# A change to a kernel

A Trainium2 kernel in raw Bass. Each change is traced through the code before it is run; then its result is given, and at the end why.

## The inputs

From the reference program:

~~~python
D_MODEL = 2048
BATCH = 1
SEQ = 256
DEPTH = 1
A_HEADS = 16
A_KV_HEADS = 4
A_HEAD_DIM = 64
A_GROUP = A_HEADS // A_KV_HEADS
WINDOW = 128
A_BLOCK = 128
A_Q_WIDTH = A_HEADS * A_HEAD_DIM
A_KV_WIDTH = A_KV_HEADS * A_HEAD_DIM
N_BUCKETS = 32
MAX_DISTANCE = 128
B_HEADS = 4
B_KEY_DIM = 128
B_VAL_DIM = 256
B_QK_WIDTH = B_HEADS * B_KEY_DIM
B_V_WIDTH = B_HEADS * B_VAL_DIM
B_GATE_RANK = 16
B_GATE_TAU = 16.0
B_CHUNK = 64
D_FF = -(-(8 * D_MODEL) // (3 * 256)) * 256
EPS = 1e-6
NEG_INF = -1e30
IN_SPLITS = (A_Q_WIDTH, A_KV_WIDTH, A_KV_WIDTH,
             B_QK_WIDTH, B_QK_WIDTH, B_V_WIDTH, B_GATE_RANK, B_V_WIDTH,
             D_MODEL, D_MODEL)
IN_WIDTH = sum(IN_SPLITS)
CHUNK = 64
Q_BLOCK = 128
ROPE_THETA = 500000.0
N_MEM = 256
MLA_HEADS = 8
MLA_NOPE = 128
MLA_ROPE = 64
MLA_V = 128
MLA_Q_LORA = 512
MLA_KV_LORA = 256
DSA_HEADS = 8
DSA_HEAD_DIM = 128
DSA_ROT = DSA_HEAD_DIM // 4
IDX_HEADS = 16
IDX_DIM = 64
IDX_ROT = IDX_DIM // 4
TOPK_MAX = 256
X_HEADS = 4
def setup_inputs(seed=0):
    out = dict(first_inputs(seed))
    for name, value in second_inputs(seed + 1).items():
        if name != "x":
            out[name + "_2"] = value
    return out
def setup_inputs(seed=0):
    import zlib
    import numpy as np
    out = dict(_drawn_inputs(seed))
    spreads = {}
    factors = {'sinks': 4.952,
     'gla_norm_g': 3.458,
     'g_cq_2': 8.0,
     'g_ckv_2': 8.0,
     'g_cross_2': 8.0,
     'g_mem_2': 8.0,
     'g_mlp_2': 9.563,
     'g_final_2': 7.934}
    for name, (base, spread) in spreads.items():
        noise = np.random.default_rng([zlib.crc32(name.encode()), seed]).standard_normal(out[name].shape)
        drawn = base * np.exp(spread * noise) if base else spread * noise
        out[name] = __import__('jax').numpy.asarray(drawn.astype(out[name].dtype))
    for name, factor in factors.items():
        out[name] = (out[name] * factor).astype(out[name].dtype)
    return out
~~~

## The kernel

This version passes the check below. Parts that the changes do not touch are left out, as marked.

~~~python
from contextlib import ExitStack
import numpy as np
import concourse.bass as bass
from concourse import mybir
F32 = mybir.dt.float32
F32R = mybir.dt.float32r
I32 = mybir.dt.int32
ALU = mybir.AluOpType
ACT = mybir.ActivationFunctionType
X = mybir.AxisListType.X
P = 128
SEQ, D = 256, 2048
NT = SEQ // P
DC = D // P
EPS = 1e-6
NEG = -1e30
RING = 4
LEAD = RING - 1
CK = 2
COLS = 512
# ... lines 21 to 24 left out
M_HEADS, M_NOPE, M_ROPE, M_VAL = 8, 128, 64, 128
# ... lines 26 to 30 left out
PI_BELOW = float(np.nextafter(np.float32(np.pi), np.float32(0)))
ROUND = 1.5 * 2.0 ** 23
C_HEADS, C_DIM = 4, 128
D_FF1, D_FF2 = 5632, 8192
# ... lines 35 to 40 stand in the diff
    plain = (0, 4, 5, 6, 7)
    for x in PLAN:
        if x == "S":
            s += 1
# ... lines 45 to 50 left out
PAIRS = pair_tiles()
SEVEN_AT = [i for i, x in enumerate(PAIRS) if x[2] == 0]
APART = [SEVEN_AT[q] + h for q in OWN_PLACE for h in range(2)]
# ... lines 54 to 77 left out
    half = M_ROPE // 2
# ... lines 79 to 83 left out
    seen = (dist >= 0) & (dist < 128)
# ... lines 85 to 90 left out
TRANSPOSES = {
# ... lines 92 to 125 left out
for name, src, i0 in (("glu6", "hb0", 20), ("glu5", "hb0", 0), ("relu5", "hb0", 16), ("relu6", "hb1", 20),
                      ("relu3", "hb0", 0), ("relu4", "hb1", 4)):
# ... lines 128 to 132 left out
    for kind, heads in (("A", A_HEADS), ("M", M_HEADS), ("S", S_HEADS), ("C", C_HEADS)):
# ... lines 134 to 140 left out
def attention_slots(kind):
    a, n = GROUP0[kind], NGROUPS[kind]
    slots = []
    for j in range(n + 2):
        slot = [("scores", a + j)] if j < n else []
# ... lines 146 to 153 left out
def make_block(w, k0, kc, c0, n, lhs, l0, evac, arg=0, needs=(), turn=0):
    return dict(w=w, k0=k0, kc=kc, c0=c0, n=n, lhs=lhs, l0=l0, evac=evac, arg=arg, needs=needs, norm=NORM_OF.get(w), ahead=0, turn=turn)
def tiles_in(b):
    return -(-b["kc"] // CK)
# ... lines 158 to 163 stand in the diff
    out, slots, n = [], list(slots), 0
    for s in dense:
        out.append(s)
        if s[0] == "tile":
            n += 1
            if n % every == 0 and slots:
                out += slots.pop(0)
    for s in slots:
        out += s
    return out
# ... lines 174 to 177 left out
def into_norm(n, blocks, turns):
    out = []
    for j, b in enumerate(blocks):
        if b is None:
            continue
        steps = [("tile", b, k) for k in range(tiles_in(b))] + [("evac", b, (0, 1))]
        out += after_tiles(steps, {k: both(f"u{i}") for (jj, k), i in turns.items() if jj == j}) + pieces_of_norm(n, j)
    return out
def out_of_norm(n, first, whole=None):
    tiles = [("tile", first, k) for k in range(whole or tiles_in(first))]
# ... lines 188 to 190 left out
def schedule():
    S = []
    w = lambda c0, n, evac, arg=0, needs=(): block_steps("w_in", 0, DC, c0, n, "xT", 0, evac, arg, needs)
    T = lambda j, t: ("T", f"x{j}", t)
    ssq = lambda n, j: [("ssq", n, j, t) for t in range(NT)]
    roots = lambda n: [("rstd", n, t) for t in range(NT)]
    first = w(0, 512, "qkva", 0, {0: "x0a", 1: "x0b", 2: "x1", 4: "x2", 6: "x3"})
    part = lambda k, t: ("part", first[0][1], k, t)
# ... lines 199 to 207 left out
    for c0, n, skip in ((0, 384, G_RANK), (384, 320, 0), (704, 320, 0)):
# ... lines 209 to 227 left out
    merged = tuple(f"merged{j}" for j in range(4))
    blocks = [make_block("w_out", 0, DC, 512 * j, 512, "xT", 0, "add", 512 * j, () if j else merged) for j in range(4)]
    sums_ = into_norm(2, blocks, {(3, 2): 0, (3, 4): 1, (3, 6): 2})
# ... lines 231 to 238 stand in the diff
    S += [("x_sums",)] + weave(up(0), [[], [("angles",)], [], [], [("x_split",)]], 1) + [("swiglu_up", 0, 6)]
    S += down("w_ffn_down", 0, 0, "glu6")
    S += [("swiglu_up", 5, 6), ("gain", 3), ("gain", 4)]
    blocks = [make_block("w_ffn_down", 24, 20, 512 * j, 512, "hT", 0, "add", 512 * j, () if j else hidden_needs("glu5", 5), 4)
              for j in range(4)]
    sums_ = into_norm(3, blocks, {(3, 2): 0, (3, 4): 1, (3, 6): 2})
# ... lines 245 to 276 left out
    steps = into_norm(5, [make_block("w_out_2", 8, 8, 512 * j, 512, "xT", 8, "add", 512 * j, () if j else ("s0", "s1"))
                          for j in range(4)], {(2, 1): 0, (2, 3): 1, (3, 2): 2})
# ... lines 279 to 293 left out
    S += [("T", "co1", 1), ("tile", o[0], 1), ("evac", o[0], (0, 1))] + pieces_of_norm(6, 0)
# ... lines 295 to 306 left out
    last = make_block("w_down_2", 48, 16, 1536, 512, "hT", 0, "add", 1536, (), 8)
# ... lines 308 to 312 left out
    return number(S)
def hidden_needs(name, n):
    return (None,) * (n - 1) + (name,)
# ... lines 316 to 323 stand in the diff
        at = dict(c, nth=seen.get(kind, 0))
        seen[kind] = at["nth"] + 1
        if kind in ("tile", "part"):
# ... lines 327 to 333 left out
            at["last"] = k == tiles_in(b) - 1
            c["lead"] += kind == "tile"
            if ts == (0,):
                at["tile"] += ahead
                ahead += 1
            else:
                ahead -= kind == "part"
                c["tile"] += 1
# ... lines 342 to 349 stand in the diff
            what = s[1]["evac"]
            at["root"] = wrote.get(("root", 1))
            for t in s[2]:
                wrote[what, s[1]["arg"], t] = c["block"]
# ... lines 354 to 364 left out
        elif kind in ("rstd", "c_root", "gla_root"):
# ... lines 366 to 372 left out
        elif kind in UNIT_STEPS:
# ... lines 374 to 389 left out
        elif kind in ("swiglu_up", "relu2_up"):
# ... lines 391 to 393 left out
            assert c["lead"] == c["tile"] + LEAD
            apart |= {c["tile"] + 16 * r + k for r in range(n) for k in APART}
            c["tile"] += 16 * n
            c["lead"] += 16 * n
            c["block"] += 2 * n
            c["unit"] += per * n
# ... lines 400 to 405 stand in the diff
            assert c["tile"] % RING == 0
        out.append((s, at))
    landed, seen = [], [0] * RING
# ... lines 409 to 417 stand in the diff
            return ctx.enter_context(nc.semaphore(name))
        base = (nc.sbuf_base + 63) // 64 * 64
        top = [base]
# ... lines 421 to 429 left out
        sums = put("sums", [P, 9, NT, 4])
# ... lines 431 to 433 left out
        w_hi = put("w_hi", [P, RING, CK, COLS], F32R)
        w_lo = put("w_lo", [P, RING, CK, COLS], F32R)
        xT = (put("xT_hi", [P, DC, SEQ], F32R), put("xT_lo", [P, DC, SEQ], F32R))
        X0 = top[0]
        x_sb = put("x_sb", [P, NT, D])
        ARENA = top[0]
        K = 1024
        def arena(name, shape, at, dt=F32):
            return put(name, shape, dt, at=ARENA + int(at * K))
# ... lines 443 to 450 left out
        SH = 52
        bias = arena("bias", [P, A_HEADS, SEQ], SH)
        still = arena("still", [P, COLS], SH, F32R)
# ... lines 454 to 456 left out
        p1 = arena("p1", [P, 2, 2, 258], SH + 40.25)
# ... lines 458 to 475 left out
        hT = (arena("hT_hi", [P, 24, SEQ], 0, F32R), arena("hT_lo", [P, 24, SEQ], 24, F32R))
        hb = arena("hb", [P, 2, NT, 512], 48)
        sil = arena("sil", [P, NT, 512], 56)
        s_raw = arena("s_raw", [P, 2, CK, COLS], 90)
        b_sum = arena("b_sum", [P, 4, COLS], 66)
        b_sum_hi = arena("b_sum_hi", [P, 4, COLS], 74, F32R)
# ... lines 482 to 487 stand in the diff
        gain = arena("gain", [P, D], 96)
        gain4 = arena("gain4", [P, D], 80)
        idx = arena("idx", [P, NT, 1104], 0)
        iqT = (arena("iqT_hi", [P, I_HEADS // 2, SEQ], 9, F32R), arena("iqT_lo", [P, I_HEADS // 2, SEQ], 17, F32R))
# ... lines 492 to 527 left out
        bank = [ctx.enter_context(nc.psum_tensor(f"unit{i}", [P, 512], F32)) for i in range(2)]
        psS = ctx.enter_context(nc.psum_tensor("psS", [P, 2, 256], F32))
        psO = ctx.enter_context(nc.psum_tensor("psO", [P, 2, 256], F32))
        keep_bias = nc.dram_tensor("keep_bias", [A_HEADS, C_BIASW], F32, kind="Internal")
        w_landed = [sem(f"w_landed{i}") for i in range(RING)]
        s_landed = [sem(f"s_landed{b}") for b in range(2)]
        hi_split = sem("hi_split")
        lo_split = sem("lo_split")
        tile_done = sem("tile_done")
# ... lines 537 to 560 left out
        squares = sem("squares")
        gained = sem("gained")
# ... lines 563 to 576 left out
        silu_done, relu_done, p1_copied = sem("silu_done"), sem("relu_done"), sem("p1_copied")
        x_summed, a_hi_split, a_lo_split = sem("x_summed"), sem("a_hi_split"), sem("a_lo_split")
        b_summed, b_hi_split = sem("b_summed"), sem("b_hi_split")
        b_lo_split, shared_read, seven_done = sem("b_lo_split"), sem("shared_read"), sem("seven_done")
# ... lines 581 to 591 left out
        def block_read(eng, b, t):
            eng.wait_ge(acc_free[b % 2][t], b // 2 + 1)
# ... lines 594 to 599 left out
        def units_read(eng, n):
            for i in range(2):
                if n >= i:
                    eng.wait_ge(unit_free[i], (n - i) // 2 + 1)
# ... lines 604 to 612 left out
        for s, at in SCHEDULE:
            if s[0] == "evac":
                BLOCK[s[1]["evac"], s[1]["arg"]] = at["block"]
        BUF = dict(qkva=qkva, gla=gla, glow=glow, idx=idx, c=c_sb, mq=mq, mkv=mkv, dsa=dsa, cqo=cqo)
# ... lines 617 to 668 left out
        def left(b, nth, t):
            what, arg, n, ac = b["evac"], b["arg"], b["n"], acc[nth % 2][t]
            to = BUF[what][:, t, arg:arg + n]
# ... lines 672 to 678 left out
        def outputs(kind, t, h, dv):
            to = {"A": qkva, "M": mout, "S": dsa, "C": cqo}[kind]
# ... lines 681 to 684 left out
        def loop_of(s):
            return s[0] == "swiglu_up", (s[2] if s[0] == "swiglu_up" else s[2] // 2) - 1
        def halves_of(pos):
            return [(q, h) for q, at_ in enumerate(SEVEN_AT) for h in range(2) if pos == at_ - 2 + h]
# ... lines 689 to 699 stand in the diff
            return (s_raw[:] if q in OWN_PLACE else w_raw[:, k:k + 2]).rearrange("p b c n -> p (b c) n")
        def whole(glu, b, t):
            return sil[:, t, :] if glu and b == 0 else hb[:, b, t, :]
        ident = cst[:, C_IDENT:C_IDENT + P]
        block = ctx.enter_context(nc.Block())
        @block.sync
        def _(sp):
            tok = lambda a: a.rearrange("(t p) d -> p t d", p=P)
            sp.dma_start(x_sb[:, 0, 0:256], t_in["x"][0, 0:P, 0:256]).then_inc(x0a_in[0], 16)
            def x_columns(a, b, landed):
                sp.dma_start(x_sb[:, :, a:b], tok(t_in["x"][0])[:, :, a:b]).then_inc(landed, 16)
            def tile(slot, free, src, kc, n):
                if free is not None:
                    sp.wait_ge(lo_split, free)
                sp.dma_start(w_raw[:, slot, 0:kc, 0:n], src.rearrange("(c p) n -> p c n", p=P)).then_inc(w_landed[slot], 16)
            for s, at in SCHEDULE:
                i = at["tile"]
                if s[0] == "tile" or s[0] == "part" and s[3] == 0:
# ... lines 718 to 721 left out
                    elif 2 <= i < 5:
                        x_columns(512 * (i - 1), 512 * i, x_in[i - 1])
                    r = (b["k0"] + k * CK) * P
                    tile(i % RING, i - RING + 1 if i >= RING else None,
# ... lines 726 to 731 stand in the diff
                        for k in FETCHES:
                            b, pair, _ = PAIRS[k]
                            row = slice(2 * pair * P, (2 * pair + 2) * P)
                            if glu:
# ... lines 736 to 738 left out
                            if k not in APART and k != 8:
                                sp.wait_ge(lo_split, i + k - RING + 1 + r * 16)
                            sp.dma_start(raw(k)[0], src.rearrange("(c p) n -> p c n", p=P)).then_inc(
# ... lines 742 to 747 left out
                elif s[0] == "store":
                    _, n, j, t = s
# ... lines 750 to 754 left out
        def _(pool):
            steps = [0]
            def after(ins):
                steps[0] += 1
                ins.then_inc(pool_step, 1)
                pool.wait_ge(pool_step, steps[0])
# ... lines 761 to 776 left out
            def rotate(which, t):
                v, half = heads_view(which, t)
# ... lines 779 to 785 left out
                for dst, a, b in zip(tmp, (x1, x2, x2, x1), (cos, sin, cos, sin)):
                    last = pool.tensor_tensor(dst, a, b, ALU.mult)
                after(last)
                pool.tensor_tensor(x1, tmp[0], tmp[1], ALU.subtract)
# ... lines 790 to 800 stand in the diff
                if s[0] == "ssq" and s[1:] == (1, 0, 0):
                    pool.wait_ge(tile_done, 3)
                    pool.dma_start(relb[0:32, :], t_in["rel_bias"]).then_inc(small_in, 16)
                    pool.dma_start(gup[0:G_RANK, :], t_in["w_gate_up"]).then_inc(small_in, 16)
                    pool.dma_start(gup[G_RANK:G_RANK + 1, :], t_in["b_gate"]).then_inc(small_in, 16)
                    rows(glag[:], t_in["gla_norm_g"][0], small_in)
                    rows(sinks_b[:], t_in["sinks"][0], small_in)
                    for t in range(NT):
                        pool.dma_start(pos_i[:, t:t + 1], t_in["positions_2"][0, t * P:(t + 1) * P].unsqueeze(1)).then_inc(small_in, 16)
# ... lines 810 to 823 left out
                elif s[0] == "gained":
                    _, n, j, t = s
# ... lines 826 to 882 left out
                elif s[0] == "evac" and s[1]["evac"] == "merge":
                    j = s[1]["arg"] // 512
                    for t in range(NT):
# ... lines 886 to 888 left out
                        pool.tensor_tensor(sigA[:, t, c], sigA[:, t, c], sigB[:, t, c], ALU.add).then_inc(
# ... lines 890 to 893 left out
                elif s[0] == "gain_mem":
                    j = s[1]
                    c = slice(512 * j, 512 * j + 512)
                    pool.wait_ge(mem_in[j], 16)
                    pool.wait_ge(gain_mem_in, 16)
                    for t in range(NT):
# ... lines 900 to 920 stand in the diff
                elif s[0] == "c_squares":
                    pool.wait_ge(x_normed, 8)
                    rows(gcq[:, 0:512], t_in["g_cq_2"][0], gcq_in)
                    rows(gcq[:, 512:768], t_in["g_ckv_2"][0], gcq_in)
# ... lines 925 to 929 left out
                elif s[0] == "rope":
                    which = s[1]
                    blocks = {"idx": [("idx", 368 * j) for j in range(3)], "kr": [("c", 416)],
# ... lines 933 to 939 left out
        def _(act):
            act.dma_start(cst[:, C_IDENT:C_IDENT + P], t_in["const"][:, C_IDENT:C_IDENT + P]).then_inc(ident_in, 16)
            act.dma_start(gain_rows[:], t_in["norm_mix_g"][0].rearrange("(c p) -> c p", p=P)).then_inc(gain_rows_in, 16)
            act.dma_start(x_sb[:, 1, 0:256], t_in["x"][0, P:2 * P, 0:256]).then_inc(x0a_in[1], 16)
            def split_hi(i, slot, uses, free, kc=CK, n=COLS):
                act.wait_ge(w_landed[slot], uses)
                if free is not None:
# ... lines 947 to 953 stand in the diff
            def hidden_hi(c, t, unit):
# ... lines 955 to 972 stand in the diff
                    act.wait_ge(rstd_ready, at["root"] + 1)
                    act.wait_ge(gained, at["gained"] + 1)
                    act.activation(u[:, t, c], u[:, t, c], ACT.Copy, scale=stat[:, 4 * n + t:4 * n + t + 1]).then_inc(
                        result_ready[0], 1)
                elif s[0] == "gain_T":
                    act.wait_ge(gain_turned, 1)
                    act.activation(gain_T[:], psO[:, 0, 0:DC], ACT.Copy).then_inc(gain_T_ready, 1)
                elif s[0] == "ssq":
                    _, n, j, t = s
# ... lines 982 to 997 left out
                elif s[0] == "T":
                    name, t = s[1], s[2]
                    _, _, w, n, dst, i0, mode = TRANSPOSES[name]
# ... lines 1001 to 1125 left out
                elif s[0] in ("swiglu_up", "relu2_up"):
                    glu, n = loop_of(s)
                    T, m0 = at["tile"], at["seven"]
# ... lines 1129 to 1134 left out
                    def activated(b, r):
                        for t in range(NT):
                            act.wait_ge(acc_free[(B + b) % 2][t], (B + b) // 2 + 1 + r)
                            v = whole(glu, b, t)
                            act.activation(v, v, ACT.Silu if glu else ACT.Relu, scale=over_rms(2 if glu else 6, t)).then_inc(
                                silu_done if glu else relu_done, 1)
                    def squared(b, r):
                        for t in range(NT):
                            v = hb[:, b, t, :]
                            act.wait_ge(relu_done, at["relus"] + 2 * b + t + 1 + r * 4)
                            act.activation(v, v, ACT.Square).then_inc(h2_ready, 1)
                    with act.Fori(0, n) as r:
                        for k in range(16):
                            for q, h in halves_of(k):
                                if h == 1:
                                    b_hi(q, h, r)
# ... lines 1151 to 1157 stand in the diff
                            if k == SEVEN_AT[-1] + 2:
                                act.wait_ge(seven_done, m0 + SEVENS + 1 + r * SEVENS)
                                if glu:
                                    act.wait_ge(acc_free[(B + 1) % 2][0], (B + 1) // 2 + r)
                                act.activation(whole(glu, 0, 0), psS[:].rearrange("p i k -> p (i k)"), ACT.Copy).then_inc(p1_copied, 1)
# ... lines 1163 to 1171 left out
        def _(pe):
            def products(ac, b_lhs, l0, kc, slot, n, t, start, stop):
                hi_, lo_ = b_lhs
# ... lines 1175 to 1179 left out
            def dense_tile(i, p, free, lhs, l0, kc, n, first, last, more=0, ts=(0, 1)):
                pe.wait_ge(lo_split, i + 1 + more)
                for t in ts:
                    if first and free is not None:
                        pe.wait_ge(acc_free[p][t], free)
                    ins = products(acc[p], lhs, l0, kc, i % RING, n, t, first, last)
                    if t == 0 and last:
# ... lines 1187 to 1195 stand in the diff
                def product(out_, left_, right, start=None):
                    for n, (l, k) in enumerate(((0, 0), (1, 0), (0, 1))):
                        ins = pe.matmul(out_, left_[l], right[k], start=bool(start) and n == 0, stop=start is not None and last and n == 2,
                                        skip_group_check=True)
                    return ins
                pe.wait_ge(lo_split, i + 1 + r * 16)
                product(acc[B % 2][0][:], x(0, 1), w(1, 0))
                if first:
                    pe.wait_ge(shared_read, m // SEVENS + 1 + r)
                product(flat(psS), x(0, 0), w(0, 0), first).then_inc(tile_done, 1)
                pe.wait_ge(lo_split, i + 2 + r * 16)
                product(acc[(B + 1) % 2][0][:], a(2), w(1, 1)).then_inc(tile_done, 1)
                pe.wait_ge(b_lo_split, 2 * m + 3 + r * (2 * SEVENS))
                product(flat(psO), a(0), s(0), first)
                pe.wait_ge(b_lo_split, 2 * m + 4 + r * (2 * SEVENS))
                product(acc[B % 2][1][:], x(1, 1), s(3))
                if first:
                    for t in range(NT):
                        pe.wait_ge(unit_free[t], units[0] + r * units[1])
                product(bank[0][:], a(3), s(1), first)
                product(bank[1][:], a(1), s(2), first).then_inc(seven_done, 1)
# ... lines 1217 to 1223 left out
            def source_ready(name, t, at):
                src, col, w, _, _, _, _ = TRANSPOSES[name]
# ... lines 1226 to 1286 left out
            LAST_T = {"A": "ak", "M": "mr", "S": "sk1", "C": "cqq"}
            for s, at in SCHEDULE:
                U, B = at["unit"], at["block"]
# ... lines 1290 to 1296 stand in the diff
                    if at["tile"] == 0:
                        t = s[3]
                        pe.wait_ge(hi_split, 1)
# ... lines 1300 to 1303 left out
                        pe.wait_ge(lo_split, 1)
# ... lines 1305 to 1322 left out
                elif s[0] == "T":
                    name, t = s[1], s[2]
                    _, _, w, n, _, _, _ = TRANSPOSES[name]
# ... lines 1326 to 1442 left out
                elif s[0] in ("swiglu_up", "relu2_up"):
                    glu, n = loop_of(s)
                    T, m0, h2 = at["tile"], at["seven"], at["hidden"]
                    assert U % 2 == 0
                    def hidden(b, t):
                        transpose_pieces(t, [hb[:, b, t, c * P:(c + 1) * P] for c in range(4)])
                    pe.wait_ge(a_lo_split, at["sums"])
                    with pe.Fori(0, n) as r:
                        for k, (b, pair, seven) in enumerate(PAIRS):
# ... lines 1452 to 1458 stand in the diff
                                for t in range(NT):
                                    pe.wait_ge(unit_free[t], U // 2 + k + r * 2)
                                    if k == 0:
                                        pe.wait_ge(shared_read, m0 // SEVENS + 1 + r)
                                    pe.wait_ge(h2_ready, h2 - 4 + 2 * k + t + 1 + r * 4)
                                    hidden(k, t)
                        if glu:
                            pe.wait_ge(shared_read, m0 // SEVENS + 2 + r)
                            for t in range(NT):
                                pe.wait_ge(acc_free[(B + 1) % 2][t], (B + 1) // 2 + r)
                                hidden(0, t)
        @block.vector
        def _(dve):
            steps = [0]
            def after(ins):
                steps[0] += 1
                ins.then_inc(dve_step, 1)
                dve.wait_ge(dve_step, steps[0])
            def lead(i):
                if i >= TILES:
# ... lines 1479 to 1484 stand in the diff
            def lo(name, bk, w, n, dst, i0, t):
                dve.tensor_tensor(dst[1][0:w, i0:i0 + n, t * P:(t + 1) * P], turned(name, bk, w, n),
                                  dst[0][0:w, i0:i0 + n, t * P:(t + 1) * P].bitcast(F32), ALU.subtract).then_inc(
                    unit_free[bk], 1)
            def hidden_lo(bk, c, t):
                dve.tensor_tensor(hT[1][:, bass.ds(c, 4), t * P:(t + 1) * P],
                                  bank[bk][:].rearrange("p (c q) -> p c q", q=P),
                                  hT[0][:, bass.ds(c, 4), t * P:(t + 1) * P].bitcast(F32), ALU.subtract).then_inc(
# ... lines 1493 to 1503 left out
            def loop_lead(T, pos, r):
                i, (src, c) = T + pos, raw(pos)
                dve.wait_ge(hi_split, i + 1 + r * 16)
                dve.tensor_tensor(w_lo[:, i % RING, c], src[:, c], w_hi[:, i % RING, c].bitcast(F32), ALU.subtract).then_inc(lo_split, 1)
            GLA_ROOT = [at["root"] for s, at in SCHEDULE if s[0] == "gla_root"]
            for s, at in SCHEDULE:
                U, B = at["unit"], at["block"]
                if s[0] == "lead" or s[0] == "tile":
                    lead(at["lead"])
                elif s[0] == "ssq":
                    _, n, j, t = s
# ... lines 1515 to 1587 left out
                elif s[0] == "evac":
# ... lines 1589 to 1629 left out
                    elif what == "add":
                        if arg == 0 and s[1]["w"] == "w_out":
                            dve.wait_ge(x_again_in, 16)
                        if arg == 0 and s[1]["w"] == "w_out_2" and s[1]["k0"] == 0:
                            dve.wait_ge(x_normed, 8)
                        for t in s[2]:
# ... lines 1636 to 1644 stand in the diff
                    sb_, _, _, scale, _ = attention(kind)
                    if kind == "A" and t == 0 and h % 8 == 0:
                        dve.wait_ge(bias_in[h // 4], 16)
                        dve.wait_ge(bias_in[h // 4 + 1], 16)
# ... lines 1649 to 1787 left out
                elif s[0] in ("swiglu_up", "relu2_up"):
                    glu, n = loop_of(s)
                    T, m0, S0, own = at["tile"], at["seven"], at["split"], steps[0]
# ... lines 1791 to 1794 left out
                    def b_sums(q, r):
                        B, m = seven_weights(q), 2 * (m0 + q)
                        dve.wait_ge(b_summed, m + 1 + r * (2 * SEVENS))
                        step(dve.tensor_tensor(b_sum[:, 2], b_sum[:, 1], B[:, 0], ALU.add), q + 1, r)
                        dve.tensor_tensor(b_sum[:, 3], B[:, 1], b_sum[:, 2], ALU.subtract).then_inc(b_summed, 1)
                    def b_lo(q, h, r):
                        dve.wait_ge(b_hi_split, 2 * (m0 + q) + h + 1 + r * (2 * SEVENS))
# ... lines 1802 to 1808 stand in the diff
                        dve.tensor_tensor(whole(glu, 0, 1), second, bank[0][:], ALU.add)
                        p5 = psO[:].rearrange("p i k -> p (i k)")
                        step(dve.tensor_tensor(whole(glu, 1, 0), second, p5, ALU.add), SEVENS + 2, r)
                        dve.tensor_tensor(second, whole(glu, 0, 1), p5, ALU.add).then_inc(shared_read, 1)
                    def add_own(b, r):
                        if b == 0:
                            dve.wait_ge(shared_read, m0 // SEVENS + 2 + r)
                        for t in range(NT):
                            if t == 0:
                                dve.wait_ge(acc0_done, B + b + 1 + r * 2)
# ... lines 1819 to 1860 left out
    arrays, t_in = {}, {}
# ... lines 1862 to 1864 left out
        t_in[name] = nc.dram_tensor(f"in_{name}", a.shape, _mybir.dt.from_np(a.dtype), kind="ExternalInput").ap()
# ... lines 1866 to 1871 left out
~~~

## The check

Each version is built for the chip and then run in the instruction-level simulator with its race detector on. The run must end, and the outputs must be finite and agree with the reference within bounds. A version can fail by a data race, a semaphore race, a deadlock, NaN or inf, wrong values, a read of memory that it has not written, or a refusal by the build. The simulator fills memory that was never written with NaN and refuses most reads of bytes that still belong to an earlier tile.

## Change 1, to the kernel above

~~~diff
--- before.py
+++ after.py
@@ -35,6 +35,7 @@
 PLAN = "001S010S11S01"
 SEVENS = 3
 OWN_PLACE = (0, 2)
+DOWN_PLAN = "00101101S0101S1010S01"
 FETCHES = (0, 1, 2, 3, 4, 5, 8, 6, 7, 9, 10, 11, 12, 13, 14, 15)
 def pair_tiles():
     k, s, out = [0, 0], 0, []
@@ -158,6 +159,27 @@
 def block_steps(*args, **kw):
     b = make_block(*args, **kw)
     return [("tile", b, k) for k in range(tiles_in(b))] + [("evac", b, (0, 1))]
+def block_pair(w, k0, c0, needs, turn, turns=()):
+    b = [make_block(w, k0, 24, c0 + 512 * j, 512, "hT", 0, "add", c0 + 512 * j, needs, turn) for j in range(2)]
+    plain = [k for k in range(12) if not 1 <= k <= SEVENS]
+    k, q, out, tiles, turns = [0, 0], 0, [], 0, [()] + list(turns)
+    for i, x in enumerate(DOWN_PLAN):
+        if x == "S":
+            out.insert(-1, ("half", 0, q))
+            out.insert(-1, ("half", 1, q))
+            out.append(("seven", b[0], b[1], q))
+            q += 1
+            continue
+        j = int(x)
+        out.append(("tile", dict(b[1], ahead=1) if j and k[0] < len(plain) else b[j], plain[k[j]]))
+        k[j] += 1
+        out += turns.pop(0) if turns else ()
+        if k[j] == len(plain):
+            out += [("shared", c0, j), ("evac", b[j], (0, 1))]
+    return out
+def with_rest(c0, steps):
+    i = [n for n, s in enumerate(steps) if s[0] == "tile"][:2]
+    return steps[:i[0] + 1] + [("shared", c0, 2)] + steps[i[0] + 1:i[1] + 1] + [("shared", c0, 3)] + steps[i[1] + 1:]
 def both(name):
     return [("T", name, t) for t in range(NT)]
 def weave(dense, slots, every):
@@ -231,8 +253,10 @@
     S += sums_[:3] + both("merged3") + sums_[3:]
     def down(w, k0, turn, *last):
         needs = (None,) * (6 - len(last)) + last
-        blocks = [block_steps(w, k0, 24, 512 * j, 512, "hT", 0, "add", 512 * j, () if j else needs, turn) for j in range(4)]
-        return weave(blocks[0], [[]] + [both(x) for x in last], 1) + [s for b in blocks[1:] for s in b]
+        one = block_pair(w, k0, 0, needs, turn, [both(x) for x in last])
+        i = [n for n, s in enumerate(one) if s[0] == "half"][0]
+        one = [("h_sums", 2 + turn)] + one[:i] + [("h_split",)] + one[i:]
+        return one + with_rest(0, block_pair(w, k0, 1024, (), turn)) + [("shared", 1024, 2), ("shared", 1024, 3)]
     gate = lambda j, needs=(): ("w_ffn_gate", 0, DC, 512 * j, 512, "xT", 0, "silu", 0, needs)
     up = lambda j: block_steps("w_ffn_up", 0, DC, 512 * j, 512, "xT", 0, "glu", 0)
     S += out_of_norm(2, make_block(*gate(0, U_NEEDS)))
@@ -316,8 +340,8 @@
 UNIT_STEPS = ("T", "probs_T", "bias_row", "gate_z", "gate_sum", "gate_decay", "state", "gla_att",
               "gla_out", "idx")
 def number(steps):
-    out, shapes, wrote, seen, apart = [], {}, {}, {}, set()
-    c = dict(tile=0, lead=0, block=0, unit=0, split=0, hidden=0, seven=0, pairs=0, relus=0, silus=0, sums=0, squares=0, root=0, gained=0)
+    out, shapes, wrote, seen, apart, sevenths = [], {}, {}, {}, set(), {}
+    c = dict(tile=0, lead=0, block=0, unit=0, split=0, hidden=0, seven=0, places=0, pairs=0, relus=0, silus=0, sums=0, squares=0, root=0, gained=0)
     ahead = 0
     for s in steps:
         kind = s[0]
@@ -342,8 +366,16 @@
             shapes[at["tile"]] = (min(CK, b["kc"] - CK * k), b["n"])
         elif kind == "lead":
             c["lead"] += 1
-        elif kind == "x_split":
+        elif kind in ("x_split", "h_split"):
             c["sums"] += 1
+        elif kind == "seven":
+            for h in range(2):
+                sevenths[c["tile"]] = (h, c["places"])
+                apart.add(c["tile"])
+                c["tile"] += 1
+                c["lead"] += 1
+            c["seven"] += 1
+            c["places"] += 1
         elif kind == "x_sums":
             at["x_split"] = max(wrote[f"u{j}", 1] for j in range(2))
         elif kind == "evac":
@@ -400,6 +432,7 @@
             c["split"] += per * n
             c["hidden"] += 4 * n if per == 4 else 0
             c["seven"] += SEVENS * n
+            c["places"] += len(OWN_PLACE) * n
             c["pairs"] += n
             c["relus"] += 4 * n if per == 4 else 0
             c["silus"] += 2 * n if per == 2 else 0
@@ -409,9 +442,9 @@
     for i in range(c["tile"]):
         seen[i % RING] += i not in apart
         landed.append(seen[i % RING])
-    return out, c["tile"], wrote, shapes, landed
+    return out, c["tile"], wrote, shapes, landed, sevenths
 def build(nc, t_in, out):
-    SCHEDULE, TILES, LAST_UNIT, SHAPES, LANDED = schedule()
+    SCHEDULE, TILES, LAST_UNIT, SHAPES, LANDED, SEVENTHS = schedule()
     ctx = ExitStack()
     with ctx:
         def sem(name):
@@ -482,6 +515,10 @@
         b_sum_lo = arena("b_sum_lo", [P, 4, COLS], 82, F32R)
         a_sum_hi = arena("a_sum_hi", [P, 4, SEVENS, P], 98, F32R)
         a_sum_lo = arena("a_sum_lo", [P, 4, SEVENS, P], 60, F32R)
+        h_sum_hi = arena("h_sum_hi", [P, 4, SEVENS, P], 48, F32R)
+        h_sum_lo = arena("h_sum_lo", [P, 4, SEVENS, P], 54, F32R)
+        h_whole = arena("h_whole", [P, 2 * SEVENS, SEQ], 74)
+        h_sum = arena("h_sum", [P, 4, SEVENS, P], 82)
         x_whole = arena("x_whole", [P, 2 * SEVENS, SEQ], 0)
         a_sum = arena("a_sum", [P, 4, SEVENS, P], 8)
         u = arena("u", [P, NT, D], 64)
@@ -689,11 +726,11 @@
         def raw(pos):
             b, _, s = PAIRS[pos % 16]
             return (s_raw[:, b] if pos % 16 in APART else w_raw[:, pos % RING]), slice(1 if s == 1 else 0, CK)
-        def landing(T, m0, pos, r):
+        def landing(T, p0, pos, r):
             k = pos % 16
             if k in APART:
                 n = len(OWN_PLACE)
-                return s_landed[PAIRS[k][0]], 16 * (m0 // SEVENS * n + APART.index(k) // 2 + pos // 16 * n + 1) + r * (16 * n)
+                return s_landed[PAIRS[k][0]], 16 * (p0 + APART.index(k) // 2 + pos // 16 * n + 1) + r * (16 * n)
             return w_landed[k % RING], 16 * LANDED[T + pos] + r * (16 * IN_RING[k % RING])
         def seven_weights(q):
             k = SEVEN_AT[q] % RING
@@ -726,6 +763,14 @@
                          t_in[b["w"]][r:r + kc * P, b["c0"]:b["c0"] + b["n"]], kc, b["n"])
                     if i == 7:
                         sp.dma_start(cst[:, P:], t_in["const"][:, P:]).then_inc(const_in, 16)
+                elif s[0] == "seven":
+                    b, q = s[1], s[3]
+                    r = (b["k0"] + (q + 1) * CK) * P
+                    sp.wait_ge(lo_split, i - RING + 1)
+                    for h in range(2):
+                        c = s[1 + h]["c0"]
+                        sp.dma_start(s_raw[:, h], t_in[b["w"]][r:r + CK * P, c:c + 512].rearrange("(c p) n -> p c n", p=P)).then_inc(
+                            s_landed[h], 16)
                 elif s[0] in ("swiglu_up", "relu2_up"):
                     glu, n = loop_of(s)
                     with sp.Fori(0, n) as r:
@@ -790,11 +835,21 @@
                 last = pool.tensor_tensor(x2, tmp[2], tmp[3], ALU.add)
                 last.then_inc(roped[which], 1)
                 pool.wait_ge(roped[which], t + 1)
-            def b_sums(T, m0, q, r):
+            def input_sums(src, l0, total, to):
+                for j in range(0, 2 * SEVENS, 2):
+                    ins = pool.tensor_tensor(total[:, j:j + 2, :], src[0][:, l0 + j:l0 + j + 2, :].bitcast(F32),
+                                             src[1][:, l0 + j:l0 + j + 2, :].bitcast(F32), ALU.add)
+                after(ins)
+                v = total[:].rearrange("p (i c) (t q) -> p c t i q", c=2, q=P)
+                pool.tensor_tensor(to[:, 3], v[:, 0, 0], v[:, 0, 1], ALU.subtract)
+                after(pool.tensor_tensor(to[:, 0], v[:, 0, 1], v[:, 1, 1], ALU.add))
+                after(pool.tensor_tensor(to[:, 1], to[:, 0], v[:, 0, 0], ALU.subtract))
+                pool.tensor_tensor(to[:, 2], v[:, 1, 0], to[:, 1], ALU.subtract).then_inc(x_summed, 1)
+            def b_sums(T, m0, p0, q, r):
                 k, m = SEVEN_AT[q], 2 * (m0 + q)
                 B = seven_weights(q)
                 for pos in (k, k + 1):
-                    pool.wait_ge(*landing(T, m0, pos, r))
+                    pool.wait_ge(*landing(T, p0, pos, r))
                 pool.wait_ge(b_lo_split, m + 2 + r * (2 * SEVENS))
                 pool.tensor_tensor(b_sum[:, 0:2], B[:, 2:4], B[:, 0:4:2], ALU.subtract).then_inc(b_summed, 1)
             for s, at in SCHEDULE:
@@ -900,21 +955,24 @@
                         pool.tensor_tensor(mem_u[:, t, c], mem_sb[:, t, c], gain_mem[:, c], ALU.mult).then_inc(mem_gained, 1)
                 elif s[0] == "x_sums":
                     units_read(pool, at["x_split"])
-                    for j in range(0, 2 * SEVENS, 2):
-                        ins = pool.tensor_tensor(x_whole[:, j:j + 2, :], xT[0][:, j + CK:j + CK + 2, :].bitcast(F32),
-                                                 xT[1][:, j + CK:j + CK + 2, :].bitcast(F32), ALU.add)
-                    after(ins)
-                    v = x_whole[:].rearrange("p (i c) (t q) -> p c t i q", c=2, q=P)
-                    pool.tensor_tensor(a_sum[:, 3], v[:, 0, 0], v[:, 0, 1], ALU.subtract)
-                    after(pool.tensor_tensor(a_sum[:, 0], v[:, 0, 1], v[:, 1, 1], ALU.add))
-                    after(pool.tensor_tensor(a_sum[:, 1], a_sum[:, 0], v[:, 0, 0], ALU.subtract))
-                    pool.tensor_tensor(a_sum[:, 2], v[:, 1, 0], a_sum[:, 1], ALU.subtract).then_inc(x_summed, 1)
+                    input_sums(xT, CK, x_whole, a_sum)
+                elif s[0] == "h_sums":
+                    units_read(pool, at["unit"] - 1)
+                    pool.wait_ge(seven_done, at["seven"] + 1)
+                    input_sums(hT, s[1], h_whole, h_sum)
+                elif s[0] == "half" and s[1] == 0:
+                    m = 2 * at["seven"]
+                    for h in range(2):
+                        pool.wait_ge(s_landed[h], 16 * (at["places"] + 1))
+                    pool.wait_ge(b_lo_split, m + 2)
+                    B = s_raw[:].rearrange("p b c n -> p (b c) n")
+                    pool.tensor_tensor(b_sum[:, 0:2], B[:, 2:4], B[:, 0:4:2], ALU.subtract).then_inc(b_summed, 1)
                 elif s[0] in ("swiglu_up", "relu2_up"):
                     _, n = loop_of(s)
                     pool.wait_ge(unit_done, at["unit"])
                     with pool.Fori(0, n) as r:
                         for q in range(SEVENS):
-                            b_sums(at["tile"], at["seven"], q, r)
+                            b_sums(at["tile"], at["seven"], at["places"], q, r)
                 elif s[0] == "load_x":
                     pool.wait_ge(merged_ready, 8)
                     pool.dma_start(x_sb[:], t_in["x"][0].rearrange("(t p) d -> p t d", p=P)).then_inc(x_again_in, 16)
@@ -947,7 +1005,12 @@
                     act.wait_ge(tile_done, free)
                 act.activation(w_hi[:, slot, 0:kc, 0:n], w_raw[:, slot, 0:kc, 0:n], ACT.Copy).then_inc(hi_split, 1)
             def lead(i):
-                if i < TILES:
+                if i in SEVENTHS:
+                    h, place = SEVENTHS[i]
+                    act.wait_ge(s_landed[h], 16 * (place + 1))
+                    act.wait_ge(tile_done, i - RING + 1)
+                    act.activation(w_hi[:, i % RING, h:CK], s_raw[:, h, h:CK], ACT.Copy).then_inc(hi_split, 1)
+                elif i < TILES:
                     split_hi(i, i % RING, 16 * LANDED[i], i - RING + 1 if i >= RING else None, *SHAPES.get(i, (CK, COLS)))
             def hi(name, bk, w, n, dst, i0, t):
                 act.activation(dst[0][0:w, i0:i0 + n, t * P:(t + 1) * P], turned(name, bk, w, n), ACT.Copy).then_inc(unit_hi, 1)
@@ -955,18 +1018,28 @@
                 act.wait_ge(unit_done, unit)
                 act.activation(hT[0][:, bass.ds(c, 4), t * P:(t + 1) * P],
                                bank[t][:].rearrange("p (c q) -> p c q", q=P), ACT.Copy).then_inc(unit_hi, 1)
-            def loop_lead(T, m0, pos, r):
+            def loop_lead(T, p0, pos, r):
                 i, (src, c) = T + pos, raw(pos)
-                act.wait_ge(*landing(T, m0, pos, r))
+                act.wait_ge(*landing(T, p0, pos, r))
                 act.wait_ge(tile_done, i - RING + 1 + r * 16)
                 act.activation(w_hi[:, i % RING, c], src[:, c], ACT.Copy).then_inc(hi_split, 1)
             for s, at in SCHEDULE:
                 U, B = at["unit"], at["block"]
                 if s[0] == "lead" or s[0] == "tile":
                     lead(at["lead"])
-                elif s[0] == "x_split":
-                    act.wait_ge(x_summed, at["nth"] + 1)
-                    act.activation(a_sum_hi[:], a_sum[:], ACT.Copy).then_inc(a_hi_split, 1)
+                elif s[0] == "seven":
+                    lead(at["lead"])
+                    lead(at["lead"] + 1)
+                elif s[0] == "half":
+                    h, m = s[1], at["seven"]
+                    act.wait_ge(b_summed, 2 * m + h + 1)
+                    if h == 0:
+                        act.wait_ge(seven_done, m + 1)
+                    act.activation(b_sum_hi[:, 2 * h:2 * h + 2], b_sum[:, 2 * h:2 * h + 2], ACT.Copy).then_inc(b_hi_split, 1)
+                elif s[0] in ("x_split", "h_split"):
+                    to, src = (a_sum_hi, a_sum) if s[0] == "x_split" else (h_sum_hi, h_sum)
+                    act.wait_ge(x_summed, at["sums"] + 1)
+                    act.activation(to[:], src[:], ACT.Copy).then_inc(a_hi_split, 1)
                 elif s[0] == "scaled" and s[2] < 2:
                     _, n, j, t = s
                     c = slice(512 * j, 512 * j + 512)
@@ -1151,7 +1224,7 @@
                             if not glu and k in (1, 2):
                                 for t in range(NT):
                                     hidden_hi(r * 8 + 4 * (k - 1), t, U + 2 * (k - 1) + t + 1 + r * 4)
-                            loop_lead(T, m0, k + LEAD, r)
+                            loop_lead(T, at["places"], k + LEAD, r)
                             for q, h in halves_of(k):
                                 if h == 0:
                                     b_hi(q, h, r)
@@ -1187,9 +1260,9 @@
                         ins.then_inc(acc0_done, 1)
                 if 1 in ts:
                     ins.then_inc(tile_done, 1)
-            def seven_products(i, m, pair, B, units, first, last, r):
-                x = lambda t, c: [v[:, 2 * pair + c, t * P:(t + 1) * P] for v in xT]
-                a = lambda j: [v[:, j, pair - 1, :] for v in (a_sum_hi, a_sum_lo)]
+            def seven_products(i, m, lhs, l0, sums_, B, units, first, last, r):
+                x = lambda t, c: [v[:, l0 + c, t * P:(t + 1) * P] for v in lhs]
+                a = lambda j: [v[:, j] for v in sums_]
                 w = lambda c, b: [v[:, (i + b) % RING, c, :] for v in (w_hi, w_lo)]
                 s = lambda j: [v[:, j, :] for v in (b_sum_hi, b_sum_lo)]
                 flat = lambda v: v[:].rearrange("p i k -> p (i k)")
@@ -1290,7 +1363,12 @@
                 if s[0] in UNIT_STEPS:
                     bank_free(U)
                     ps = bank[U % 2]
-                if s[0] in ("tile", "part"):
+                if s[0] == "seven":
+                    q, turn = s[3], s[1]["turn"]
+                    pe.wait_ge(a_lo_split, at["sums"])
+                    seven_products(at["tile"], at["seven"], hT, turn + CK * (q + 1), [v[:, :, q] for v in (h_sum_hi, h_sum_lo)], B,
+                                   (U // 2, 0), q == 0, q == SEVENS - 1, 0)
+                elif s[0] in ("tile", "part"):
                     b, k = s[1], s[2]
                     if at["need"] is not None:
                         units_read(pe, at["need"])
@@ -1452,7 +1530,8 @@
                             p, free = (B + b) % 2, (B + b) // 2 + r
                             if seven == 0:
                                 q = SEVEN_AT.index(k)
-                                seven_products(T + k, m0 + q, pair, B, (U // 2, 1) if glu else (U // 2 + 2, 2), q == 0, q == SEVENS - 1, r)
+                                seven_products(T + k, m0 + q, xT, CK * pair, [v[:, :, pair - 1] for v in (a_sum_hi, a_sum_lo)], B,
+                                               (U // 2, 1) if glu else (U // 2 + 2, 2), q == 0, q == SEVENS - 1, r)
                             elif seven is None:
                                 dense_tile(T + k, p, free, xT, CK * pair, CK, 512, k == FIRST_AT[b], k == LAST_AT[b], r * 16)
                             if not glu and k < 2:
@@ -1479,6 +1558,11 @@
                     return
                 dve.wait_ge(hi_split, i + 1)
                 slot = i % RING
+                if i in SEVENTHS:
+                    h, _ = SEVENTHS[i]
+                    dve.tensor_tensor(w_lo[:, slot, h:CK], s_raw[:, h, h:CK], w_hi[:, slot, h:CK].bitcast(F32), ALU.subtract).then_inc(
+                        lo_split, 1)
+                    return
                 kc, n = SHAPES.get(i, (CK, COLS))
                 dve.tensor_tensor(w_lo[:, slot, 0:kc, 0:n], w_raw[:, slot, 0:kc, 0:n],
                                   w_hi[:, slot, 0:kc, 0:n].bitcast(F32), ALU.subtract).then_inc(lo_split, 1)
@@ -1636,9 +1720,40 @@
                             acc_ready(dve, b, t, last)
                             v = x_sb[:, t, arg:arg + 512]
                             dve.tensor_tensor(v, v, ac[t][:], ALU.add).then_inc(acc_free[b % 2][t], 1)
-                elif s[0] == "x_split":
-                    dve.wait_ge(a_hi_split, at["nth"] + 1)
-                    dve.tensor_tensor(a_sum_lo[:], a_sum[:], a_sum_hi[:].bitcast(F32), ALU.subtract).then_inc(a_lo_split, 1)
+                elif s[0] == "seven":
+                    lead(at["lead"])
+                    lead(at["lead"] + 1)
+                elif s[0] == "half":
+                    h, m = s[1], at["seven"]
+                    v = slice(2 * h, 2 * h + 2)
+                    if h == 0:
+                        B = s_raw[:].rearrange("p b c n -> p (b c) n")
+                        dve.wait_ge(b_summed, 2 * m + 1)
+                        after(dve.tensor_tensor(b_sum[:, 2], b_sum[:, 1], B[:, 0], ALU.add))
+                        dve.tensor_tensor(b_sum[:, 3], B[:, 1], b_sum[:, 2], ALU.subtract).then_inc(b_summed, 1)
+                    dve.wait_ge(b_hi_split, 2 * m + h + 1)
+                    dve.tensor_tensor(b_sum_lo[:, v], b_sum[:, v], b_sum_hi[:, v].bitcast(F32), ALU.subtract).then_inc(b_lo_split, 1)
+                elif s[0] == "shared":
+                    _, c0, part = s
+                    x_ = lambda b, t: x_sb[:, t, c0 + 512 * b:c0 + 512 * b + 512]
+                    p1, p5 = (v[:].rearrange("p i k -> p (i k)") for v in (psS, psO))
+                    p6, p7 = bank[0][:], bank[1][:]
+                    if part == 0:
+                        dve.wait_ge(seven_done, at["seven"] + 1)
+                    else:
+                        for t in range(NT):
+                            block_read(dve, at["block"] - 1, t)
+                    for b, t, src in (((0, 0, p1), (0, 1, p1), (1, 0, p1), (1, 1, p1)), ((0, 1, p7), (1, 0, p7), (1, 1, p7)),
+                                      ((0, 1, p6), (1, 0, p5), (1, 1, p6)), ((1, 1, p5),))[part]:
+                        ins = dve.tensor_tensor(x_(b, t), x_(b, t), src, ALU.add)
+                    if part == 3:
+                        ins.then_inc(shared_read, 1)
+                    else:
+                        after(ins)
+                elif s[0] in ("x_split", "h_split"):
+                    to, src, hi_ = (a_sum_lo, a_sum, a_sum_hi) if s[0] == "x_split" else (h_sum_lo, h_sum, h_sum_hi)
+                    dve.wait_ge(a_hi_split, at["sums"] + 1)
+                    dve.tensor_tensor(to[:], src[:], hi_[:].bitcast(F32), ALU.subtract).then_inc(a_lo_split, 1)
                 elif s[0] == "scores":
                     g = s[1]
                     kind, t, h, nk = GROUPS[g]
@@ -1802,7 +1917,7 @@
                         v = slice(2 * h, 2 * h + 2)
                         dve.tensor_tensor(b_sum_lo[:, v], b_sum[:, v], b_sum_hi[:, v].bitcast(F32), ALU.subtract).then_inc(b_lo_split, 1)
                     def shared_sums(r):
-                        dve.wait_ge(p1_copied, m0 // SEVENS + 1 + r)
+                        dve.wait_ge(p1_copied, at["pairs"] + 1 + r)
                         dve.wait_ge(seven_done, m0 + SEVENS + 1 + r * SEVENS)
                         second = whole(glu, 1, 1)
                         step(dve.tensor_tensor(second, whole(glu, 0, 0), bank[1][:], ALU.add), SEVENS + 1, r)
~~~

### Trace

1. The hunks in order.
 - `DOWN_PLAN`, `block_pair`, `with_rest`: two 24-chunk down blocks interleaved, with tiles 1..3 done as seven-product places.
 - `down`: adds `h_sums`, `h_split`, `half`, `seven`, `shared`.
 - `number`: counter `places`, map `sevenths`, `sums` on `h_split`.
 - Arena: `h_sum_hi` 48K, `h_sum_lo` 54K, `h_whole` 74K, `h_sum` 82K.
 - `landing`: takes `p0`. SP: two loads into `s_raw` per seven.
 - Pool: `input_sums`, `half`. ACT: leads from `s_raw`, `half`, `h_split`.
 - PE: generic `seven_products`. DVE: lo leads, `half`, `shared`, and `p1_copied` counted by `pairs`.

2. Plan counts. `00101101S0101S1010S01` has nine 0s, nine 1s and three S. `plain` is [0,4,...,11], nine tiles, so every k is used. Tiles per pair are 9+9+3*2 = 24, 48 per down, the same as 4*12, so `tile % RING` keeps its value. Block 0's last tile is after the third S, so all sevens see B before its evacuation; the final 1 finds `k[0] == 9` and takes `ahead=0`. The lines that consume `ahead` are left out, though `make_block` already carries the key.

3. Transposes. `turns` becomes `[(), both(...)]`, so glu6 is turned after the second tile and before `h_split`. Does `h_sums`, placed earlier, read unready chunks? With turn 0 it reads 2..7 and glu6 writes 20..23. The relu turn is left out; the final block's turn 8 would give 10..15, away from relu3/relu4 at 0..7. `units_read(pool, at["unit"] - 1)` covers the chunks written before. The count closes.

4. Space by bytes. `h_sum_*` and `h_sum` are 4*3*128*4 = 6K; `h_whole` is 6*256*4 = 6K.
 - `h_sum_hi` 48-54 and `h_sum_lo` 54-60 lie over `hb` and `sil`. PE reads `hb` in the T steps; ACT and DVE each handle those T steps, which await the unit, before `h_split`. The overwrite follows the read.
 - `h_whole` 74-80 and `h_sum` 82-88 lie over `b_sum_hi` and `b_sum_lo`. `pool.wait_ge(seven_done, at["seven"] + 1)` waits for all earlier seven readers.
 - `a_sum_lo` 60-66 and `a_sum_hi` 98-104 survive for the second `swiglu_up`.

5. Does a first half overwrite `h_sum` too early? ACT writes `b_sum_hi` after `x_summed`, which follows Pool's reads of `h_whole`. DVE writes `b_sum_lo` after its own read and after `a_hi_split`, hence after ACT's read. Ordered.

6. After the down, the loop at r=0 turns `hb` again, and those bytes now hold `h_sum` data. Are they used? The relu code has `hidden_hi(r * 8 + 4 * (k - 1), ...)`; glu5 goes to chunk 0 later, so the r=0 result is replaced there. Under the same shape the relu r=0 result goes to 0..7 and relu3/relu4 replace it. The bytes are finite and were written. The glu chunk index is left out, but this reading agrees with `glu5` at 0 and turn 4 over 20 chunks.

7. `s_raw` reuse. Two sevens are six tiles apart: i = i_p + 6. SP waits `lo_split >= i - 3 = i_p + 3`, which means the lo of tile i_p+2 is done. DVE does that at tile i_p-1, right after both halves (`insert(-1)`). Half 1 waited for `b_hi_split` 2m+2, which ACT gives after `b_summed` 2m+2, so Pool's and DVE's reads of `s_raw` are complete. The lo leads of i_p and i_p+1 are below the count. Loads on one `s_landed[h]` are thus one at a time, which the Trainium skill's DMA page asks for when a semaphore is shared. Count per seven: 16, awaited as `16 * (places + 1)`; loops add 2n places, and `landing` has the same arithmetic. No race.

8. `b_summed`, `b_lo_split`, `seven_done`. For seven m, Pool raises `b_summed` to 2m+1 and DVE to 2m+2; ACT waits 2m+h+1. PE waits `b_lo_split` 2m+3 and 2m+4, agreeing with the passing loop's offset of two; Pool waits 2m+2, the halves of m-1. ACT half 0 waits `seven_done` m+1, the previous seven under the loop's offset of one. `shared` part 0 sees `at["seven"]` after all three and waits for the last. Consistent.

9. Deadlock? ACT at a seven leads i+3 and i+4; the latter waits `tile_done` i+1, raised by the psS product, which needs `lo_split` i+1, `shared_read` and `a_lo_split`. All are produced by earlier schedule entries. For the second pair, parts 2 and 3 stand after its first two tiles, well ahead of its first seven, so `shared_read` m//3+1 arrives. Part 3 raises it once per three sevens, keeping `m // SEVENS`.

10. PSUM. First seven: psO and both units are written after the `shared_read` wait and `unit_free` at U//2, with U even since T steps come in pairs. Parts 2 and 3 read psO and units while PE writes only `acc`, separate banks. Part 0 waits for the final matmul; the PSUM page says matmuls complete in program order. The accumulators were started by tile k=0 of both blocks before the first S, and sevens there use no start. Tile 11 is plain and last for each block, so `acc0_done` still fires.

11. Values. The loop gives (0,0)=p1, (0,1)=p1+p7+p6, (1,0)=p1+p7+p5, (1,1)=p1+p7+p6+p5. The `shared` parts add exactly these. Weight rows `(k0 + (q+1)*CK)*P` match tiles 1..3, and the left side `turn + CK*(q+1)` does not wrap at turns 0 or 8. `w_hi[h:CK]` supplies w(0,0), w(1,0), w(1,1), all that is read.

12. DVE read-after-write on `x_sb`. The Trainium skill warns that program order does not protect a same-engine read. Parts 0, 1, 2 end in `after`; parts 1 to 3 also use `block_read` for the previous evacuation, and within one part each target is distinct. Part 3 has no `after`; its columns are next touched by a later evacuation or by a later down's `shared` part 0, behind matmuls that followed PE's `shared_read` wait, in the next pair or loop. That closes it.

13. Operands. Pool's new operations touch SBUF only; DVE's `shared` additions have one PSUM input each. Both are legal. `p1_copied` now uses `pairs`, counting loop copies alone, as needed since downs make none. `x_summed` and its splits now share `sums`, whose snapshot is taken before increment, so +1 is right.

14. No fault was found. The riskiest access is the reload of `s_raw` while its sums are read; `sp.wait_ge(lo_split, i - RING + 1)` with the halves placed before the preceding tile closes it. The remaining doubt is in left-out lines: the `ahead` handling, the relu turns and the loop waits. The forecast is a pass.

Verdict before the run: it passes the check (chance of passing: 77 in 100).

### Result

The version passed the check.

## Why change 1 passed

A near version deadlocked:

~~~text
DeadlockException: Deadlock detected!
simulate(): machine quiescent with 7 timeline(s) still parked — deadlock:
  Core 0: ACT waits for DVE, DVE waits for ACT.
  The program has branches, so an instruction said to be still to come may never run.
  Core 0: ACT is stuck at I-4279 (Activation, kernel.py:1212): acc00_free (Sem110) is 23 and must be >= 24. DVE I-19825 (TensorTensor, kernel.py:1937) would add 1, but comes 9 instructions after I-22396, where DVE is stuck; 30 more instructions would add to it.
[cut]
~~~

From that version to this one:

~~~diff
--- before.py
+++ after.py
@@ -1918,5 +1918,5 @@
                         dve.tensor_tensor(b_sum_lo[:, v], b_sum[:, v], b_sum_hi[:, v].bitcast(F32), ALU.subtract).then_inc(b_lo_split, 1)
                     def shared_sums(r):
-                        dve.wait_ge(p1_copied, m0 // SEVENS + 1 + r)
+                        dve.wait_ge(p1_copied, at["pairs"] + 1 + r)
                         dve.wait_ge(seven_done, m0 + SEVENS + 1 + r * SEVENS)
                         second = whole(glu, 1, 1)
~~~

The easiest break is a count derived from another count that this change decouples. `number` now does `c["seven"] += 1` for each down place, yet only ACT's `swiglu_up`/`relu2_up` branch raises `p1_copied`, once per trip. The down's `shared` steps add from `psS` directly and never raise it.

The first loop, `("swiglu_up", 0, 6)`, makes 5 trips: seven = 15, pairs = 5. The GLU down adds two pairs of three places, so the second loop starts with m0 = 21 and pairs = 5. The near version's `m0 // SEVENS + 1 + r` asks for 8 at r = 0. ACT's first copy there brings the count to 6. The passing line `at["pairs"] + 1 + r` asks for exactly 6.

With 8, DVE stops in `shared_sums` and never reaches the accumulator reads behind it. The message fits: ACT needs `acc00_free` 24, and DVE's `TensorTensor` that adds it comes 9 instructions after its stuck one. The wait at I-22396 is cut, so its being this one is likely; the one-line difference between the versions supports it.

`m0 // SEVENS` stays right for `shared_read`, because `shared` part 3 raises that once per three places. The rule comes from the code: a threshold must reach the increment that the wait needs and must not exceed the increments that can still arrive.

The trace in hindsight. The forecast was right. Step 13 decided it: `p1_copied` uses `pairs`, "counting loop copies alone, as needed since downs make none". It gave no numbers; they are m0 = 21, which would demand 8, against 6 available. Step 9 correctly kept `m // SEVENS` for `shared_read`. Step 14 ranked the `s_raw` reload as riskiest; its closure in step 7 recounts correctly. Steps 2, 3 and 6 rested partly on left-out lines (`ahead`, the relu turns, the GLU chunk index), and step 10 took U as even from T steps coming in pairs. The pass settles those doubts for the simulator; chip behaviour was not run.

To carry over. When a new code path advances a shared counter, recompute every semaphore threshold divided out of that counter, and check that the new path raises that same semaphore at the assumed rate.
